# A change to a kernel

A Trainium2 kernel in raw Bass. Each change is traced through the code before it is run; then its result is given, and at the end why.

## The inputs

From the reference program:

~~~python
D_MODEL = 1024
BATCH = 1
SEQ = 1024
DEPTH = 1
GRID_W = 64
CTX_LEN = 256
EPS = 1e-6
GLA_HEADS = 4
GLA_DK = D_MODEL // 16
GLA_DV = D_MODEL // 8
GLA_QK = GLA_HEADS * GLA_DK
GLA_V = GLA_HEADS * GLA_DV
GLA_RANK = 16
GLA_TAU = 16.0
GLA_CHUNK = 16
GDN_HEADS = 4
GDN_DK = D_MODEL // 8
GDN_DV = D_MODEL // 8
GDN_QK = GDN_HEADS * GDN_DK
GDN_V = GDN_HEADS * GDN_DV
GDN_CONV_DIM = 2 * GDN_QK + GDN_V
CONV_W = 3
GDN_CHUNK = 64
D_MIX = GLA_V + GDN_V
D_FF = 4 * D_MODEL
PROJ_WIDTHS = (GLA_QK, GLA_QK, GLA_V, GLA_V, GLA_RANK, GDN_CONV_DIM, GDN_V, 2 * GDN_HEADS, 2 * GDN_HEADS)
PROJ_DIM = GLA_QK * 2 + GLA_V * 2 + GLA_RANK + GDN_CONV_DIM + GDN_V + 4 * GDN_HEADS
kernel_name = "hybrid_gla_gdn_prefix_dit"
_drawn_inputs = setup_inputs
def setup_inputs(seed: int = 0) -> dict:
    key = jax.random.key(seed)
    ks = jax.random.split(key, 20)
    f32 = jnp.float32
    def nrm(k, shape, scale):
        return jax.random.normal(k, shape, f32) * scale
    x = nrm(ks[0], (BATCH, SEQ, D_MODEL), 1.0)
    c = nrm(ks[1], (BATCH, D_MODEL), 1.0)
    ctx = nrm(ks[2], (BATCH, CTX_LEN, D_MODEL), 1.0)
    c_ctx = nrm(ks[3], (D_MODEL,), 1.0)
    w_ada = nrm(ks[4], (DEPTH, D_MODEL, 6 * D_MODEL), 0.5 * D_MODEL ** -0.5)
    b_ada = nrm(ks[5], (DEPTH, 6 * D_MODEL), 0.01)
    norm1_g = 1.0 + nrm(ks[6], (DEPTH, D_MODEL), 0.02)
    norm2_g = 1.0 + nrm(ks[7], (DEPTH, D_MODEL), 0.02)
    w_in = nrm(ks[8], (DEPTH, D_MODEL, PROJ_DIM), D_MODEL ** -0.5)
    gla_w_lr = nrm(ks[9], (DEPTH, 2, GLA_RANK, GLA_QK), GLA_RANK ** -0.5)
    gla_b_lr = nrm(ks[10], (DEPTH, 2, GLA_QK), 0.1)
    gdn_conv_w = nrm(ks[11], (DEPTH, CONV_W, GDN_CONV_DIM), CONV_W ** -0.5)
    gdn_a_log = jnp.log(jax.random.uniform(ks[12], (DEPTH, 2, GDN_HEADS), f32, 1.0, 16.0))
    dt = jnp.exp(jax.random.uniform(ks[13], (DEPTH, 2, GDN_HEADS), f32, math.log(1e-3), math.log(1e-1)))
    gdn_dt_bias = dt + jnp.log(-jnp.expm1(-dt))
    gla_norm_g = 1.0 + nrm(ks[14], (DEPTH, GLA_DV), 0.02)
    gdn_norm_g = 1.0 + nrm(ks[15], (DEPTH, GDN_DV), 0.02)
    w_out = nrm(ks[16], (DEPTH, D_MIX, D_MODEL), D_MIX ** -0.5)
    w_ff1 = nrm(ks[17], (DEPTH, D_MODEL, D_FF), D_MODEL ** -0.5)
    w_ff2 = nrm(ks[18], (DEPTH, D_FF, D_MODEL), D_FF ** -0.5)
    final_norm_g = 1.0 + nrm(ks[19], (D_MODEL,), 0.02)
    return {"x": x, "c": c, "ctx": ctx, "c_ctx": c_ctx, "w_ada": w_ada, "b_ada": b_ada,
            "norm1_g": norm1_g, "norm2_g": norm2_g, "w_in": w_in, "gla_w_lr": gla_w_lr,
            "gla_b_lr": gla_b_lr, "gdn_conv_w": gdn_conv_w, "gdn_a_log": gdn_a_log,
            "gdn_dt_bias": gdn_dt_bias, "gla_norm_g": gla_norm_g, "gdn_norm_g": gdn_norm_g,
            "w_out": w_out, "w_ff1": w_ff1, "w_ff2": w_ff2, "final_norm_g": final_norm_g}
def setup_inputs(seed=0):
    import zlib
    import numpy as np
    out = dict(_drawn_inputs(seed))
    spreads = {}
    factors = {'ctx': 3.652,
     'c_ctx': 5.712,
     'b_ada': 3.335,
     'norm1_g': 7.681,
     'norm2_g': 19.709,
     'gla_b_lr': 8.0,
     'gla_norm_g': 29.598,
     'gdn_norm_g': 29.979,
     'final_norm_g': 8.16}
    for name, (base, spread) in spreads.items():
        noise = np.random.default_rng([zlib.crc32(name.encode()), seed]).standard_normal(out[name].shape)
        drawn = base * np.exp(spread * noise) if base else spread * noise
        out[name] = __import__('jax').numpy.asarray(drawn.astype(out[name].dtype))
    for name, factor in factors.items():
        out[name] = (out[name] * factor).astype(out[name].dtype)
    return out
~~~

## The kernel

This version passes the check below. Parts that the changes do not touch are left out, as marked.

~~~python
from contextlib import ExitStack
import numpy as np
import concourse.bass as bass
from concourse import mybir
F32 = mybir.dt.float32
F32R = mybir.dt.float32r
ALU = mybir.AluOpType
ACT = mybir.ActivationFunctionType
AX = mybir.AxisListType
P = 128
D = 1024
KT = D // P
NLAT, NCTX = 1024, 256
NTOK = NLAT + NCTX
TL, TC = NLAT // P, NCTX // P
NT = TL + TC
C = 64
NH = 4
# ... lines 19 to 33 left out
class Alloc:
    def __init__(self, nc, ctx, tag=""):
        self.nc, self.ctx, self.tag, self.sems = nc, ctx, tag, []
    def sb(self, name, shape, dt=F32):
        return self.ctx.enter_context(self.nc.sbuf_tensor(name, shape, dt))
    def ps(self, name, shape, dt=F32):
        return self.ctx.enter_context(self.nc.psum_tensor(name, shape, dt))
    def sem(self, name):
        if not self.sems:
            self.ctx.callback(self.clear_sems)
        self.sems.append(self.nc.alloc_semaphore(name=self.tag + name))
        return self.sems[-1]
# ... lines 46 to 56 left out
def modulate_phase(nc, A, K, S):
    with ExitStack() as ctx:
# ... lines 59 to 62 left out
        xs = m.sb("xs", [P, NT, D])
        junk = m.sb("square", [P, D])
        wa = m.sb("wa", [P, SLOTS, NEARLY])
        rows = m.sb("rows", [P, P])
        craw = m.sb("craw", [P, 2, KT])
        modrow = m.sb("modrow", [P, 512])
        ss = m.sb("ss", [P, NT])
        var = m.sb("var", [P, NT])
        lnv = m.sb("lnv", [P, NT])
# ... lines 72 to 96 left out
        def _(sp):
# ... lines 98 to 101 left out
            def load_w(k):
                if k >= SLOTS:
                    sp.wait_ge(w_used, k - SLOTS + 1)
                sp.dma_start(wa[:, k % SLOTS], wv[:, k, 0:NEARLY]).then_inc(ld_w[k % SLOTS], 16)
# ... lines 106 to 122 left out
        def _(act):
# ... lines 124 to 127 left out
            def square(t):
                act.wait_ge(ld_x[t], 16)
                if t:
                    act.wait_ge(ss_done, t)
                act.activation(junk[:], xs[:, t], ACT.Square, accum_out=ss[:, t:t + 1]).then_inc(ss_done, 1)
            def rsqrt(s):
                t0, n = segs[s]
                act.wait_ge(var_done, s + 1)
                act.activation(lnv[:, t0:t0 + n], var[:, t0:t0 + n], ACT.Ln).then_inc(ln_done, 1)
                act.wait_ge(ln_done, s + 1)
                act.activation(rstd[:, t0:t0 + n], lnv[:, t0:t0 + n], ACT.Exp, scale=-0.5).then_inc(rstd_done, 1)
# ... lines 139 to 152 left out
        def _(dve):
# ... lines 154 to 163 left out
            def low(u):
                k, s = units[u]
                t0, n = segs[s]
                dve.wait_ge(hi_done, u + 1)
                dve.tensor_tensor(K.hlo[:, k, t0 * P:(t0 + n) * P], hf[:, u % NB, :n * P],
                                  K.hhi[:, k, t0 * P:(t0 + n) * P].bitcast(F32), ALU.subtract).then_inc(lo_dve, 1)
# ... lines 170 to 239 left out
def project_phase(nc, A, K, S):
    with ExitStack() as ctx:
        m = Alloc(nc, ctx, "proj_")
        W = 256
# ... lines 244 to 253 left out
        whi = m.sb("whi", [P, 2, KT, W], F32R)
        wlo = m.sb("wlo", [P, 2, KT, W], F32R)
# ... lines 256 to 365 left out
        def _(pool):
            pool.memset(eps[:], EPS).then_inc(init_done, 1)
            pool.memset(raT[:], 1.0).then_inc(init_done, 1)
            def store_conv(i):
                u, j = conv_tiles[i]
                head = UNITS[u][3] + j
                if kinds[i] != "v":
                    n = n_norm(i)
                    pool.wait_ge(n_done, n + 1)
                    dst = S["k"] if kinds[i] == "k" else S["q"]
# ... lines 376 to 380 left out
                if kinds[i] != "q":
                    dst, head = turned_store(i)
# ... lines 383 to 397 left out
            for u, (kind, _, _, h0) in enumerate(UNITS):
                if kind in ("ka", "qa"):
                    for j in range(2):
                        pool.wait_ge(main_out, out_by[(u, kind, j)])
                        dst = S["ga_k"] if kind == "ka" else S["ga_q"]
# ... lines 403 to 408 left out
            for u, (kind, _, _, h0) in enumerate(UNITS):
                if kind in ("va", "gate"):
                    for t in range(TL if kind == "gate" else NT):
                        pool.wait_ge(main_out, out_by[(u, kind, t)])
                        dst = (S["va"][pos_of(t), :, h0 * P:h0 * P + W] if kind == "va"
# ... lines 414 to 516 left out
        def _(dve):
# ... lines 518 to 600 left out
            for i, (u, kind, j, s) in enumerate(outs):
                if kind == "lr":
                    dve.wait_ge(lr_ln, j + 1)
                    dve.scalar_tensor_tensor(lr_x[:, j % 2], lr_x[:, j % 2], 0.0, lr_e[:],
                                             ALU.min, ALU.subtract).then_inc(lr_done, 1)
# ... lines 606 to 614 left out
                if kind == "gate":
                    late_out((u - NU + 4) * TL + j)
                if u >= 1 and i + 1 == out_by[u - 1] + 1 and u + 1 < NU:
                    split(u + 1)
            dve.wait_ge(sel_done, NLATE)
            dve.tensor_tensor(K.mod[:, 16:48, 0], ps_sq[:, 1, :NLATE], K.cols[:, 16:48], ALU.add)
        @block.tensor
        def _(pe):
            pe.wait_ge(init_done, 2)
            def late_columns(g):
# ... lines 625 to 630 left out
                for k in range(KT):
                    q = slice(32 * (k % 4), 32 * (k % 4) + 32)
                    last = pe.matmul(ps_sq[q, 2 * (g % 2), :P], K.csil[:, k, :], w[:, k, :], start=(k < 4), stop=(k >= 4))
                last.then_inc(ar_ready, 1)
            def late_turn(g):
                pe.wait_ge(ar_out, g + 1)
                pe.matmul(ps_sq[:, 1, g:g + 1], arow[:, g % 2], K.sel[:, 8:9], start=True, stop=True).then_inc(sel_done, 1)
# ... lines 638 to 674 left out
            for i, (u, kind, j, s) in enumerate(outs):
# ... lines 676 to 698 left out
                else:
                    t0, n = SEG[s]
                    cs = slice(j * P, (j + 1) * P)
                    for k in range(KT):
                        last = mm3(pe, ps_main[:, i % 3, :n], whi[:, b, k, cs], wlo[:, b, k, cs],
                                   K.hhi[:, k, t0:t0 + n], K.hlo[:, k, t0:t0 + n], k == 0, k == KT - 1)
# ... lines 705 to 711 left out
def mix_phase(nc, A, K, S):
    LAST = LEVELS - 1
# ... lines 714 to 721 stand in the diff
        gcol, egc = m.sb("gcol", [P, 2, NT, NH]), m.sb("egc", [P, 2, NT, NH])
# ... lines 723 to 732 left out
        xs, xt, ys, tt = (m.sb("gdn_" + n, [P, 2, NH, C]) for n in ("xs", "xt", "ys", "tt"))
# ... lines 734 to 738 left out
        bs = m.sb("bs", [P, 3, 2, P])
# ... lines 740 to 751 stand in the diff
        ld_kc, ld_qc = two("ld_kc"), two("ld_qc")
# ... lines 753 to 756 left out
        kk_ready, kkb_done, at_done = two("kk_ready"), two("kkb_done"), two("at_done")
        x0m_done, x0t_done, x0_ready, x0_out = two("x0m_done"), two("x0t_done"), two("x0_ready"), two("x0_out")
        y_ready, y_done, pp_ready = two("y_ready"), two("y_done"), two("pp_ready")
        x_done, xt_done = two("x_done"), two("xt_done")
        bv_done, kd_done, qd_done = m.sem("bv_done"), m.sem("kd_done"), m.sem("qd_done")
        ks_ready, qs_done, r_done, tr_ready = m.sem("ks_ready"), m.sem("qs_done"), m.sem("r_done"), m.sem("tr_ready")
        dl_done, ds_ready, sta_done, st_done = m.sem("dl_done"), m.sem("ds_ready"), two("sta_done"), two("st_done")
        o_ready, o_out = m.sem("o_ready"), two("o_out")
        b_ready, b_out = m.sem("b_ready"), m.sem("b_out")
        sub_done, exp_done, wl_done = m.sem("sub_done"), m.sem("exp_done"), m.sem("wl_done")
        sc_ready, acc_step, acc_done = two("sc_ready"), m.sem("acc_step"), two("acc_done")
        kin_sub, kin_exp, kin_done = m.sem("kin_sub"), m.sem("kin_exp"), m.sem("kin_done")
        kt_ready, kt_out = m.sem("kt_ready"), m.sem("kt_out")
        gs_ready, gs_out, scan = two("gs_ready"), two("gs_out"), m.sem("gla_scan")
# ... lines 771 to 796 left out
        def _(sp):
# ... lines 798 to 803 stand in the diff
                if lat(s):
# ... lines 805 to 810 left out
            def decays(s):
# ... lines 812 to 817 left out
                for kind, dst in ((0, ebc), (1, bbc)):
                    for d in R2:
                        r = d * NT * NH + pos(d, s) * NH
                        for c in R2:
                            sp.dma_start(dst[half(c), d], S["row"][kind, r:r + NH, half(c)].partition_broadcast(C)).then_inc(ld_rows, 16)
# ... lines 823 to 862 left out
            def step(p, r):
                if p is not None:
# ... lines 865 to 874 left out
                    if lat(p):
                        sp.wait_ge(qin_done, p - TC + 1)
# ... lines 877 to 882 stand in the diff
        def _(pool):
            pool.memset(st[:], 0.0).then_inc(init_done, 1)
            def differ(s):
                pool.wait_ge(ld_rows, 128 * (s + 1))
                for d in R2:
                    pool.tensor_tensor(ebc[:, d], ebc[:, d], gcol[:, d, pos(d, s)].unsqueeze(2).broadcast_to([P, NH, C]),
                                       ALU.subtract).then_inc(diff_done, 1)
            def weigh(s):
                pool.wait_ge(e_done, s + 1)
                pool.tensor_tensor(bbc[:], ebc[:], bbc[:], ALU.mult).then_inc(eb_done, 1)
                if lat(s):
                    pool.wait_ge(eb_done, s + 1)
                    for d in R2:
                        pool.tensor_tensor(ebc[:, d], ebc[:, d], inc_m[:, d].unsqueeze(1).broadcast_to([P, NH, C]),
                                           ALU.mult).then_inc(em_done, 1)
            def scale_tokens(s):
                pool.wait_ge(ld_vt, 64 * (s + 1))
                pool.tensor_tensor(vtn[:], vtn[:], smn[:, :, s, 1].unsqueeze(3).broadcast_to([P, 2, NH, P]),
                                   ALU.mult).then_inc(bv_done, 1)
                pool.wait_ge(ld_kt, 64 * (s + 1))
                pool.tensor_tensor(ktn[:], ktn[:], smn[:, :, s, 2].unsqueeze(3).broadcast_to([P, 2, NH, P]),
                                   ALU.mult).then_inc(kd_done, 1)
            def scale_queries(s):
# ... lines 906 to 908 left out
                pool.tensor_tensor(qc[s % 2][:], qc[s % 2][:], egb[:], ALU.mult).then_inc(qd_done, 1)
            def decay_state(s, n):
# ... lines 911 to 913 left out
                for d in R2:
                    pool.tensor_tensor(st[:, d], st[:, d], aB[:, part(d, n), d, pos(d, s)].unsqueeze(2).broadcast_to([P, NH, P]),
                                       ALU.mult).then_inc(sta_done[d], 1)
# ... lines 917 to 962 left out
        def _(act):
# ... lines 964 to 1013 left out
            def keys_out(s):
                act.wait_ge(kt_ready, s + 1)
                act.activation(kint[:].rearrange("p z a n -> p (z a n)"), pg[1][:], ACT.Copy).then_inc(kt_out, 1)
            def states_out(s, c):
                act.wait_ge(gs_ready[c], s + 1)
                act.activation(K.ga_st[:, 2 * s + c].rearrange("p z a n -> p (z a n)"), pg[1 - c][:],
                               ACT.Copy).then_inc(gs_out[c], 1)
            def linear_out(s):
                act.wait_ge(og_ready, s - TC + 1)
# ... lines 1023 to 1028 stand in the diff
                if p is not None:
                    cumulate(p)
# ... lines 1031 to 1055 left out
        def _(dve):
            dve.tensor_copy(sm[:, :, :, 1], K.beta[:]).then_inc(sm_dve, 1)
            dve.wait_ge(sm_act, 4)
            dve.scalar_tensor_tensor(sm[:, :, :, 0], egc[:], -1.0, K.beta[:], ALU.mult, ALU.mult).then_inc(sm_dve, 1)
# ... lines 1060 to 1069 left out
            def system(s):
                dve.wait_ge(eb_done, s + 1)
                for d in R2:
                    dve.wait_ge(kk_ready[d], s + 1)
                    dve.tensor_tensor(kkb[:, d], cells(pd[d]), bbc[:, d], ALU.mult).then_inc(kkb_done[d], 1)
                    if lat(s):
                        dve.wait_ge(em_done, 2 * (s - TC + 1))
                        dve.tensor_tensor(att[s % 2][:, d], cells(pd[d], 1), ebc[:, d], ALU.mult).then_inc(at_done[d], 1)
            def first_inverse(s):
                for d in R2:
                    dve.wait_ge(kkb_done[d], s + 1)
                    dve.tensor_tensor(xt[:, d], kkb[:, d], lev_m[:, 1 - d, 0].unsqueeze(1).broadcast_to([P, NH, C]),
                                      ALU.mult).then_inc(x0m_done[d], 1)
                for d in R2:
                    dve.wait_ge(x0m_done[d], s + 1)
                    dve.tensor_tensor(xt[:, d], eye[:].unsqueeze(1).broadcast_to([P, NH, C]), xt[:, d],
                                      ALU.subtract).then_inc(x0t_done[d], 1)
            def level_mask(s, lev):
                for d in R2:
                    dve.wait_ge(y_ready[d], LAST * s + lev)
                    dve.tensor_tensor(ys[:, d], cells(pd[d]), lev_m[:, d, lev].unsqueeze(1).broadcast_to([P, NH, C]),
                                      ALU.mult).then_inc(y_done[d], 1)
            def level_add(s, lev):
                for d in R2:
                    dve.wait_ge(pp_ready[d], LAST * s + lev)
                    if lev < LAST:
# ... lines 1096 to 1101 stand in the diff
                for h in range(NH):
                    dve.scalar_tensor_tensor(rr[:, h], pr[0][:, head(h)], smn[:, n, s, 0, h:h + 1], vtn[:, n, h],
                                             ALU.mult, ALU.add).then_inc(r_done, 1)
            def state(s, n):
                dve.wait_ge(ds_ready, 2 * s + n + 1)
                for d in R2:
                    dve.wait_ge(sta_done[d], 2 * s + n + 1)
                    dve.tensor_tensor(st[:, d], st[:, d], bank(pr[d]), ALU.add).then_inc(st_done[d], 1)
            def outputs(s):
                if s - TC >= TL // 2:
                    dve.wait_ge(o_ready, s - TC + 1)
                    for d in R2:
                        o = K.xo[:, pos(d, s) - TC, V_A:]
                        dve.tensor_tensor(o, o, po[d][:], ALU.add).then_inc(o_out[d], 1)
            def differ_keys(s):
                dve.wait_ge(b_out, 2 * (s + 1))
                after(dve, kt_ready, s)
                dve.tensor_tensor(kin[:].rearrange("p z a (c j) -> p z (a c) j", j=C),
                                  view(bs, 256 + C - 1, [[256 - C + 1, 2], [C, 4], [0, C]]),
                                  bs[:, 1:3].rearrange("p z a (c j) -> p z (a c) j", j=C), ALU.subtract).then_inc(kin_sub, 1)
# ... lines 1122 to 1152 left out
            def advance(s):
                for c in R2:
# ... lines 1155 to 1160 left out
                    for a in R2:
                        dve.scalar_tensor_tensor(K.ga_st[:, to, 0, a], K.ga_st[:, to - 1, 0, a], K.ga_a[:, to, 0, a:a + 1],
                                                 K.ga_st[:, to, 0, a], ALU.mult, ALU.add).then_inc(scan, 1)
            def step(p, r):
# ... lines 1165 to 1171 left out
                    residual(r, 1)
                if p is not None:
# ... lines 1174 to 1179 stand in the diff
                    if lat(p):
                        for lev in range(3):
# ... lines 1182 to 1205 left out
        def _(pe):
            pe.wait_ge(ld_mask, 16 * N_MASK)
            la = lambda d: K.gdn_la[:, d].rearrange("p t h -> p (t h)")
            for x, mask in enumerate((tri, trix)):
                for d in R2:
                    pe.matmul(pg[0][:, 80 * x + 40 * d:80 * x + 40 * d + 40], mask[:, d], la(d), start=True, stop=True)
            for c in R2:
# ... lines 1213 to 1222 stand in the diff
                pe.wait_ge(ld_kc[b], 32 * (s // 2 + 1))
                if lat(s):
# ... lines 1225 to 1246 left out
            def level_y(s, lev):
                for d in R2:
# ... lines 1249 to 1253 left out
                    for h in range(NH):
                        for c in R2:
                            last = pe.matmul(pd[d][half(c), cell(h)], kkb[half(c), d, h], xs[half(c), d, h], start=True, stop=True)
# ... lines 1257 to 1267 left out
                    last.then_inc(pp_ready[d], 1)
# ... lines 1269 to 1274 stand in the diff
                        last = pe.matmul(pr[0][half(c), head(h)], kc[s % 2][:, d, h, half(c)], st[:, d, h], start=True, stop=True)
                last.then_inc(ks_ready, 1)
            def query(s, n):
# ... lines 1278 to 1280 left out
                for h in range(NH):
                    for d in R2:
                        c = part(d, n)
                        last = pe.matmul(po[d][half(c), head(h)], qc[s % 2][:, d, h, half(c)], st[:, d, h], start=(h == 0),
# ... lines 1285 to 1425 left out
            steps(step)
# ... lines 1427 to 1451 stand in the diff
        t_ready, hi_done, lo_done = m.sem("mt_ready"), m.sem("mhi_done"), m.sem("mlo_done")
# ... lines 1453 to 1457 left out
            return TL - 1 - t
# ... lines 1459 to 1466 stand in the diff
                sp.dma_start(qs[:, t % 2], S["qin"][tile(t)]).then_inc(ld_qs[t % 2], 16)
# ... lines 1468 to 1470 left out
                sp.dma_start(gates[:, t % 2], S["gate"][tile(t)]).then_inc(ld_gates[t % 2], 16)
# ... lines 1472 to 1491 stand in the diff
            gate(2)
# ... lines 1493 to 1506 left out
        @block.gpsimd
# ... lines 1508 to 1536 stand in the diff
                    act.wait_ge(ss_done, t)
                act.activation(sq[:], K.xo[:, tile(t)], ACT.Square).then_inc(sq_done, 1)
            def rsqrt(t):
                act.wait_ge(var_done, t + 1)
                act.activation(lnv[:], var[:], ACT.Ln).then_inc(ln_done, 1)
                act.wait_ge(ln_done, t + 1)
                if t:
                    act.wait_ge(y_done, t)
                act.activation(rs[:], lnv[:], ACT.Exp, scale=-0.5).then_inc(rs_done, 1)
            def high(t):
                for i in range(2):
# ... lines 1548 to 1550 left out
                    act.activation(yhi[:, t % 2, 4 * i:4 * i + 4].rearrange("p k n -> p (k n)"), ps_t[:, i],
                                   ACT.Copy).then_inc(hi_done, 1)
            def square_x1(t):
# ... lines 1554 to 1580 stand in the diff
                if t:
                    square_x1(t - 1)
                if t + 2 < TL:
                    rsqrt(t + 2)
# ... lines 1585 to 1587 left out
            act.activation(K.x1_ln[:, 2:], K.x1_var[:, 2:], ACT.Ln).then_inc(xln_done, 1)
            act.wait_ge(xln_done, 1)
            act.activation(K.x1_rs[:, 2:], K.x1_ln[:, 2:], ACT.Exp, scale=-0.5).then_inc(xrs_done, 1)
# ... lines 1591 to 1600 stand in the diff
                dve.wait_ge(ld_xs[t % 2], 16 * (t // 2 + 1))
                dve.tensor_tensor(K.xo[:, tile(t), cs], xs[:, t % 2, cs], ps_p[:, i], ALU.add).then_inc(K.x1_done, 1)
            def add_states(t):
                dve.wait_ge(inter_ready, t + 1)
                for x in range(2):
                    o = K.xo[:, tile(t), 0:V_A].rearrange("p (a x n) -> p a x n", a=2, x=2)[:, :, x]
                    dve.tensor_tensor(o, o, ps_o[:, t % 2, x, 0:2 * P].rearrange("p (a n) -> p a n", a=2),
                                      ALU.add).then_inc(o_done, 1)
            def variance(t):
                dve.wait_ge(sq_done, t + 1)
                dve.tensor_reduce(ss[:], sq[:].rearrange("p (h n) -> p h n", n=P), AX.X, ALU.add).then_inc(ss_done, 1)
                dve.wait_ge(ss_done, t + 1)
                dve.tensor_scalar(var[:], ss[:], 1.0 / P, EPS, ALU.mult, ALU.add).then_inc(var_done, 1)
            def scale(t):
# ... lines 1615 to 1617 left out
                dve.tensor_tensor(o, o, rs[:].unsqueeze(2).broadcast_to([P, 8, P]), ALU.mult).then_inc(y_done, 1)
            def low(t):
                for i in range(2):
                    dve.wait_ge(hi_done, 2 * t + i + 1)
                    hi = yhi[:, t % 2, 4 * i:4 * i + 4].rearrange("p k n -> p (k n)")
                    dve.tensor_tensor(ylo[:, t % 2, 4 * i:4 * i + 4].rearrange("p k n -> p (k n)"), ps_t[:, i], hi.bitcast(F32),
                                      ALU.subtract).then_inc(lo_done, 1)
            def advance(to, done):
                if done:
                    dve.wait_ge(scan, done)
                for a in range(2):
                    dve.scalar_tensor_tensor(K.ga_st[:, to, 1, a], K.ga_st[:, to + 1, 1, a], K.ga_a[:, to, 1, a:a + 1],
                                             K.ga_st[:, to, 1, a], ALU.mult, ALU.add).then_inc(scan, 1)
# ... lines 1631 to 1634 left out
            def normalise():
                dve.wait_ge(xss_done, TL - 2)
                dve.tensor_scalar(K.x1_var[:, 2:], K.x1_ss[:, 2:], 1.0 / D, EPS, ALU.mult, ALU.add).then_inc(xvar_done, 1)
                dve.wait_ge(xrs_done, 1)
                for t in range(TL - 2):
# ... lines 1640 to 1642 left out
                    dve.tensor_scalar(x, x, K.x1_rs[:, tile(t):tile(t) + 1], None, ALU.mult).then_inc(xn_done, 1)
            for i in range(2 * TC - 1):
                advance(2 * TC - 2 - i, 2 * i)
# ... lines 1646 to 1670 stand in the diff
                if t + 2 < TL:
                    add_states(t + 2)
# ... lines 1673 to 1677 left out
                if t + 1 < TL:
                    low(t + 1)
                if t + 2 < TL:
                    scale(t + 2)
            normalise()
# ... lines 1683 to 1699 stand in the diff
                    cc, toks = 2 * (tile(t) + TC) + c, slice(c * C, (c + 1) * C)
                    for hd in range(NH):
                        a, x = hd // 2, hd % 2
                        r = slice(x * C, (x + 1) * C)
                        for z in range(2):
                            last = pe.matmul(ps_o[toks, t % 2, x, a * P:(a + 1) * P], qs[r, t % 2, z, a, toks],
                                             K.ga_st[r, cc - 1 if z == 0 else cc + 1, z, a], start=(z == 0), stop=(z == 1))
                last.then_inc(inter_ready, 1)
            def turn(t):
# ... lines 1709 to 1711 left out
                for i in range(2):
                    for j in range(4):
# ... lines 1714 to 1721 stand in the diff
            for t in range(TL):
                if t + 2 < TL:
                    inter(t + 2)
                pe.wait_ge(lo_done, 2 * (t + 1))
                for i in range(2):
                    cs = slice(i * 512, (i + 1) * 512)
                    if t:
# ... lines 1729 to 1736 stand in the diff
                    if i == 0 and t + 1 < TL:
                        turn(t + 1)
def mlp_phase(nc, A, K, S, out):
# ... lines 1740 to 1757 left out
    with ExitStack() as ctx:
# ... lines 1759 to 1792 left out
        sc2 = m.sb("sc2", [P, KT])
# ... lines 1794 to 1799 left out
        sc_done, var_done, ln_done, rstd_done, xn_done, t_ready = sems("sc_done var_done ln_done rstd_done xn_done t_ready")
# ... lines 1801 to 1810 left out
        ld_gain, w_gated, z_done, gss_done, gsum_done, gvar_done, gln_done, grstd_done, y_done = sems(
# ... lines 1812 to 1815 left out
        def weight(n):
            p, i = hidden[n]
            raw = w1raw[:, p % 2]
            top, low = slice(0, 4), slice(4, 8)
# ... lines 1820 to 1935 left out
        def _(act):
            act.preload_act_table_set("natural_log_exp_and_others")
            def rsqrt():
                act.wait_ge(var_done, 1)
                act.activation(K.x1_ln[:, 0:2], K.x1_var[:, 0:2], ACT.Ln).then_inc(ln_done, 1)
                act.wait_ge(ln_done, 1)
                act.activation(K.x1_rs[:, 0:2], K.x1_ln[:, 0:2], ACT.Exp, scale=-0.5).then_inc(rstd_done, 1)
# ... lines 1943 to 2131 left out
                final_rsqrt(t)
        @block.vector
        def _(dve):
            dve.tensor_scalar(sc2[:], K.mod[:, 32:40, 0], 1.0, None, ALU.add).then_inc(sc_done, 1)
            dve.wait_ge(sc_done, 1)
            dve.tensor_tensor(sc2[:], sc2[:], K.cols[:, 56:64], ALU.mult).then_inc(sc_done, 1)
            dve.tensor_scalar(K.x1_var[:, 0:2], K.x1_ss[:, 0:2], 1.0 / D, EPS, ALU.mult, ALU.add).then_inc(var_done, 1)
            def shift(u):
                k, s = units[u]
                dve.wait_ge(t_ready, u + 1)
                dve.tensor_scalar(bf[:, block_of(k, s), k % 4], ps[:, 4 + u % 4], sc2[:, k:k + 1], K.mod[:, 24 + k, 0:1],
                                  ALU.mult, ALU.add).then_inc(hf_dve, 1)
            def low_piece(i, k):
# ... lines 2145 to 2147 left out
                dve.tensor_tensor(xl[i][:, k], x, xh[i][:, k].bitcast(F32), ALU.subtract).then_inc(xk_lo, 1)
            def sum_piece(k):
# ... lines 2150 to 2153 left out
                dve.tensor_tensor(t3[:, k], bf[:, B22, k], bf[:, B12, k], ALU.subtract).then_inc(t_k, 1)
            def sum_x(out, a, b, op):
                dve.tensor_tensor(flat(out), flat(a), flat(b), op).then_inc(t_dve, 1)
            def low_x(i):
                dve.wait_ge(x_hi, x_order.index(i) + 1)
                dve.tensor_tensor(flat(xl[i][:]), flat(source[i]), flat(xh[i][:]).bitcast(F32), ALU.subtract).then_inc(x_lo, 1)
            def low_w1(n):
                p, i = hidden[n]
                dve.wait_ge(w_hi, n + 1)
                dve.tensor_tensor(w1r_lo[:, i], weight(n), w1r_hi[:, i].bitcast(F32), ALU.subtract).then_inc(w_lo, 1)
            def hidden_sums(p):
# ... lines 2165 to 2167 left out
                dve.tensor_tensor(h[4], h[0], h[1], ALU.subtract).then_inc(hs_done, 1)
                dve.wait_ge(hs_done, 4 * p + 2)
                dve.tensor_tensor(h[1], h[5], h[0], ALU.subtract).then_inc(hs_done, 1)
                dve.wait_ge(hs_done, 4 * p + 3)
                dve.tensor_tensor(h[6], h[2], h[1], ALU.subtract).then_inc(hs_done, 1)
# ... lines 2173 to 2429 left out
def masks():
    t = np.arange(P)
    same = t[:, None] // C == t[None, :] // C
    tri = np.stack([same & (t[:, None] <= t[None, :]), same & (t[:, None] >= t[None, :])], 1)
    trix = np.stack([same & (t[:, None] > t[None, :]), same & (t[:, None] < t[None, :])], 1)
    p, f = (t % C)[:, None], np.arange(C)[None, :]
    chunk = np.stack([np.repeat((t // C == c)[:, None], P, 1) for c in range(2)], 1)
# ... lines 2437 to 2445 left out
    sel = np.zeros((P, 9))
# ... lines 2447 to 2450 left out
    return {"k_ident": np.eye(P, dtype=np.float32), "k_sel": f32(sel), "k_tri": f32(tri), "k_trix": f32(trix),
            "k_chunk": f32(chunk), "k_inc": f32(inc), "k_eye": f32(p == f),
# ... lines 2453 to 2455 left out
def hybrid_block(nc, A, out):
    dram = {"k": [NT, P, NH, P], "q": [NT, P, NH, P], "kt": [NT, P, NH, P], "vt": [NT, P, NH, P],
            "ga_k": [NT, P, 2, P], "ga_q": [NT, P, 2, P], "va": [NT, P, V_A], "la": [NT, P, 512],
            "gate": [TL, P, 2 * V_A], "qin": [TL, P, 2, 2, P], "row": [3, 2 * NT * NH, P],
            "x1": [TL, P, D], "hid": [7, FF // (2 * P), P, 512]}
    S = {n: nc.dram_tensor("s_" + n, s, F32, kind=SCRATCH).ap() for n, s in dram.items()}
    K = Kept()
    with ExitStack() as ctx:
# ... lines 2464 to 2478 stand in the diff
            project_phase(nc, A, K, S)
# ... lines 2480 to 2492 stand in the diff
def kernel(**inputs):
# ... lines 2494 to 2497 left out
    arrays["x"] = arrays["x"].reshape(NLAT, D)
    arrays["ctx"] = arrays["ctx"].reshape(NCTX, D)
    for n in ("w_ada", "w_in", "gla_w_lr", "gla_b_lr", "gdn_a_log", "gdn_dt_bias", "w_out", "w_ff1", "w_ff2"):
        arrays[n] = arrays[n].reshape(arrays[n].shape[1:])
    arrays.update(masks())
    A = {n: nc.dram_tensor("in_" + n, a.shape, F32, kind="ExternalInput").ap() for n, a in arrays.items()}
    out = nc.dram_tensor("out", (NLAT, D), F32, kind="ExternalOutput").ap()
# ... lines 2505 to 2509 left out
~~~

## The check

Each version is built for the chip and then run in the instruction-level simulator with its race detector on. The run must end, and the outputs must be finite and agree with the reference within bounds. A version can fail by a data race, a semaphore race, a deadlock, NaN or inf, wrong values, a read of memory that it has not written, or a refusal by the build. The simulator fills memory that was never written with NaN and refuses most reads of bytes that still belong to an earlier tile.

## Change 1, to the kernel above

~~~diff
--- before.py
+++ after.py
@@ -714,8 +714,8 @@
     with ExitStack() as ctx:
         m = Alloc(nc, ctx, "mix_")
         R2 = range(2)
-        tri, trix = m.sb("tri", [P, 2, P]), m.sb("trix", [P, 2, P])
-        chunk = m.sb("chunk", [P, 2, P])
+        tri, kint = m.sb("tri", [P, 2, P]), m.sb("kint", [P, 2, 2, P])
+        trix, chunk = kint[:, 0], kint[:, 1]
         lev_m, inc_m = m.sb("lev_m", [P, 2, LEVELS, C]), m.sb("inc_m", [P, 2, C])
         eye, smask = m.sb("eye", [P, C]), m.sb("smask", [P, LEVELS + 1, C])
         sm = m.sb("sm", [P, 2, NT, 3, NH])
@@ -740,12 +740,14 @@
         wl = m.sb("wl", [P, 3, 2, 2, P])
         kin, qin = m.sb("kin", [P, 2, 2, P]), m.sb("qin", [P, 2, 2, P])
         atg = m.sb("atg", [P, NH, C])
-        kint = m.sb("kint", [P, 2, 2, P])
         pd = [m.ps(f"pd{d}", [P, 512]) for d in R2]
         pr = [m.ps(f"pr{d}", [P, 512]) for d in R2]
         po = [m.ps(f"po{d}", [P, 512]) for d in R2]
         pg = [m.ps(f"pg{x}", [P, 512]) for x in R2]
+        gt1, ngain = m.sb("gt1", [P, D]), m.sb("ngain", [P, 2])
         two = lambda name: [m.sem(f"{name}{d}") for d in R2]
+        ld_ngain, ld_wo, wo_scaled = m.sem("ld_ngain"), two("ld_wo"), m.sem("wo_scaled")
+        rows_done, row_out = m.sem("rows_done"), m.sem("mrow_out")
         ld_mask, init_done, g_ready = m.sem("ld_mask"), m.sem("mx_init"), m.sem("g_ready")
         sm_act, sm_dve = m.sem("sm_act"), m.sem("sm_dve")
         rt_ready, rt_out, st_row = m.sem("mrt_ready"), m.sem("mrt_out"), m.sem("st_row")
@@ -798,6 +800,10 @@
             for dst, n in ((tri, "k_tri"), (trix, "k_trix"), (chunk, "k_chunk"), (lev_m, "k_lev"), (inc_m, "k_inc"),
                            (eye, "k_eye"), (smask, "k_smask")):
                 sp.dma_start(dst[:], A[n]).then_inc(ld_mask, 16)
+            def out_weight(k):
+                if k >= 2:
+                    sp.wait_ge(wo_scaled, k - 1)
+                sp.dma_start(K.wraw[:, k], A["w_out"][k * P:(k + 1) * P]).then_inc(ld_wo[k % 2], 16)
             def keys(s):
                 b = s % 2
                 after(sp, ks_ready, 2 * (s - 1))
@@ -877,6 +883,11 @@
                         sp.dma_start(S["qin"][p - TC], qin[:]).then_inc(st_qin, 16)
                     if p + 1 < NT:
                         linear(p + 1)
+                    if p == 0:
+                        for i, n in enumerate(("gla_norm_g", "gdn_norm_g")):
+                            sp.dma_start(ngain[:, i:i + 1], A[n].rearrange("a n -> n a")).then_inc(ld_ngain, 16)
+                    if p < KT:
+                        out_weight(p)
             steps(step)
             sp.wait_ge(st_qin, 16 * TL)
         @block.gpsimd
@@ -1023,6 +1034,10 @@
                 act.activation(K.xo[:, s - TC, 0:V_A], pg[1][:], ACT.Copy).then_inc(og_out, 1)
             act.wait_ge(ld_mask, 16 * N_MASK)
             decay(0)
+            for x in range(4):
+                act.wait_ge(rows_done, x + 1)
+                dst = gt1 if x < 2 else K.gt2
+                act.activation(dst[:, (x % 2) * 512:(x % 2 + 1) * 512], (po + pr)[x][:], ACT.Copy).then_inc(row_out, 1)
             def step(p, r):
                 if r is not None:
                     delta(r, 0)
@@ -1096,6 +1111,13 @@
                         dve.tensor_tensor(xs[:, d], xs[:, d], cells(pd[d]), ALU.subtract).then_inc(x_done[d], 1)
                     dve.tensor_tensor((xt if lev < LAST else tt)[:, d], xt[:, d], cells(pd[d], 1),
                                       ALU.subtract).then_inc(xt_done[d], 1)
+            def scale_weight(k):
+                dve.wait_ge(ld_wo[k % 2], 16 * (k // 2 + 1))
+                if k == 0:
+                    dve.wait_ge(ld_ngain, 32)
+                    dve.wait_ge(row_out, 2)
+                w = K.wraw[:, k]
+                dve.scalar_tensor_tensor(w, w, ngain[:, k // NH:k // NH + 1], gt1[:], ALU.mult, ALU.mult).then_inc(wo_scaled, 1)
             def residual(s, n):
                 dve.wait_ge(ks_ready, 2 * s + n + 1)
                 dve.wait_ge(bv_done, s + 1)
@@ -1174,6 +1196,8 @@
                     differ_keys(p)
                     level_mask(p, 1)
                 if r is not None:
+                    if 2 <= r + 1 < KT + 2:
+                        scale_weight(r - 1)
                     state(r, 1)
                 if p is not None:
                     level_add(p, 1)
@@ -1213,10 +1237,20 @@
                 last = pe.matmul(pg[0][:, 160 + 80 * c:240 + 80 * c], chunk[:, c],
                                  K.gdn_la[:].rearrange("p d t h -> p (d t h)"), start=True, stop=True)
             last.then_inc(g_ready, 1)
+            def rows(x):
+                for i in range(4):
+                    c = (16 if x < 2 else 40) + 4 * (x % 2) + i
+                    last = pe.matmul((po + pr)[x][:, i * P:(i + 1) * P], K.mod[:, c, 0:1].broadcast_to([P, P]), K.ident[:],
+                                     start=True, stop=True)
+                last.then_inc(rows_done, 1)
+            rows(0)
+            rows(1)
             pe.wait_ge(sm_act, 4)
             for x, cols in enumerate((gcol, K.beta, egc)):
                 last = pe.transpose(pg[1][:80, x * P:(x + 1) * P], cols[:].rearrange("p d t h -> p (d t h)"), K.ident[:])
             last.then_inc(rt_ready, 1)
+            rows(2)
+            rows(3)
             pe.wait_ge(init_done, 1)
             def system(s):
                 b = s % 2
@@ -1269,6 +1303,8 @@
             def predict(s, n):
                 for d in R2:
                     after(pe, st_done[d], 2 * s + n)
+                if s == 0 and n == 0:
+                    pe.wait_ge(row_out, 4)
                 for h in range(NH):
                     for d in R2:
                         c = part(d, n)
@@ -1427,25 +1463,19 @@
 def merge_phase(nc, A, K, S):
     with ExitStack() as ctx:
         m = Alloc(nc, ctx, "merge_")
-        NW = 3
-        wraw = m.sb("wraw", [P, NW, D])
+        wraw = K.wraw
         whi, wlo = m.sb("wohi", [P, KT, D], F32R), m.sb("wolo", [P, KT, D], F32R)
-        gt1 = m.sb("gt1", [P, D])
-        gcol = m.sb("ngain", [P, 2])
         qs = m.sb("qs", [P, 2, 2, 2, P])
         gates = m.sb("gates", [P, 2, D])
-        xs = m.sb("mxs", [P, 2, D])
+        xs, sq_x1 = wraw[:, 0:2], wraw[:, 2:4]
         sq = m.sb("msq", [P, D])
-        ss, var, lnv, rs = (m.sb(n, [P, 8]) for n in ("mss", "mvar", "mlnv", "mrs"))
+        ss, var, lnv, rs = (K.spare[:, 32 + 8 * i:40 + 8 * i] for i in range(4))
         yhi, ylo = m.sb("yhi", [P, 2, KT, P], F32R), m.sb("ylo", [P, 2, KT, P], F32R)
         ps_o = m.ps("mps_o", [P, 2, 2, 512])
         ps_t = m.ps("mps_t", [P, 2, 512])
         ps_p = m.ps("mps_p", [P, 2, 512])
-        row_bank = [ps_p[:, 0], ps_p[:, 1], ps_o[:, 1, 0], ps_o[:, 1, 1]]
-        ld_wo, ld_gain = [m.sem(f"ld_wo{b}") for b in range(NW)], m.sem("ld_gain")
         ld_qs, ld_gates, ld_xs = ([m.sem(f"{n}{b}") for b in range(2)] for n in ("ld_qs", "ld_gates", "ld_xs"))
-        rows_done, row_out = m.sem("rows_done"), m.sem("mrow_out")
-        wo_scaled, wo_hi, wo_lo = m.sem("wo_scaled"), m.sem("wo_hi"), m.sem("wo_lo")
+        wo_hi, wo_lo_pool, wo_lo_dve = m.sem("wo_hi"), m.sem("wo_lo_pool"), m.sem("wo_lo_dve")
         inter_ready, o_done, sq_done, ss_done = m.sem("inter_ready"), m.sem("mo_done"), m.sem("msq_done"), m.sem("mss_done")
         var_done, ln_done, rs_done = m.sem("mvar_done"), m.sem("mln_done"), m.sem("mrs_done")
         gated, y_done = m.sem("gated"), m.sem("my_done")
@@ -1459,8 +1489,6 @@
         block = ctx.enter_context(nc.Block())
         @block.sync
         def _(sp):
-            for i, n in enumerate(("gla_norm_g", "gdn_norm_g")):
-                sp.dma_start(gcol[:, i:i + 1], A[n].rearrange("a n -> n a")).then_inc(ld_gain, 16)
             def states_query(t):
                 if t >= 2:
                     sp.wait_ge(inter_ready, t - 1)
@@ -1472,20 +1500,15 @@
             def load_x(t):
                 if t >= 2:
                     sp.wait_ge(K.x1_done, 2 * (t - 1))
+                elif t == 0:
+                    sp.wait_ge(wo_lo_dve, 1)
+                else:
+                    sp.wait_ge(wo_lo_pool, 1)
                 sp.dma_start(xs[:, t % 2], A["x"][tile(t) * P:(tile(t) + 1) * P]).then_inc(ld_xs[t % 2], 16)
-            def load_w(k):
-                if k >= NW:
-                    sp.wait_ge(wo_lo, k - NW + 1)
-                sp.dma_start(wraw[:, k % NW], A["w_out"][k * P:(k + 1) * P]).then_inc(ld_wo[k % NW], 16)
             states_query(0)
-            load_w(0)
             gate(0)
             states_query(1)
-            load_w(1)
-            load_w(2)
             gate(1)
-            for k in range(NW, KT):
-                load_w(k)
             load_x(0)
             load_x(1)
             states_query(2)
@@ -1508,29 +1531,23 @@
         def _(pool):
             def low_w(k):
                 pool.wait_ge(wo_hi, k + 1)
-                pool.tensor_tensor(wlo[:, k], wraw[:, k % NW], whi[:, k].bitcast(F32), ALU.subtract).then_inc(wo_lo, 1)
+                pool.tensor_tensor(wlo[:, k], wraw[:, k], whi[:, k].bitcast(F32), ALU.subtract).then_inc(wo_lo_pool, 1)
             def gate(t):
                 pool.wait_ge(ld_gates[t % 2], 16 * (t // 2 + 1))
                 pool.wait_ge(sq_done, t + 1)
                 pool.tensor_tensor(K.xo[:, tile(t)], K.xo[:, tile(t)], gates[:, t % 2], ALU.mult).then_inc(gated, 1)
-            low_w(0)
             low_w(1)
-            low_w(2)
             gate(0)
             low_w(3)
-            low_w(4)
             low_w(5)
             gate(1)
-            low_w(6)
-            low_w(7)
             for t in range(2, TL):
                 gate(t)
         @block.scalar
         def _(act):
             act.preload_act_table_set("natural_log_exp_and_others")
             def high_w(k):
-                act.wait_ge(wo_scaled, k + 1)
-                act.activation(whi[:, k], wraw[:, k % NW], ACT.Copy).then_inc(wo_hi, 1)
+                act.activation(whi[:, k], wraw[:, k], ACT.Copy).then_inc(wo_hi, 1)
             def square(t):
                 act.wait_ge(o_done, 2 * (t + 1))
                 if t:
@@ -1554,27 +1571,23 @@
                 act.wait_ge(K.x1_done, 2 * (t + 1))
                 if t:
                     act.wait_ge(xss_done, t)
+                else:
+                    act.wait_ge(wo_lo_dve, 2)
+                    act.wait_ge(wo_lo_pool, 2)
                 act.activation(sq_x1[:, t % 2], K.xo[:, tile(t)], ACT.Square,
                                accum_out=K.x1_ss[:, tile(t):tile(t) + 1]).then_inc(xss_done, 1)
-            sq_x1 = wraw
-            for r in range(4):
-                act.wait_ge(rows_done, r + 1)
-                dst = gt1 if r < 2 else K.gt2
-                act.activation(dst[:, (r % 2) * 512:(r % 2 + 1) * 512], row_bank[r], ACT.Copy).then_inc(row_out, 1)
-            high_w(0)
+            for k in range(3):
+                high_w(k)
             square(0)
-            high_w(1)
-            high_w(2)
+            high_w(3)
             rsqrt(0)
-            high_w(3)
-            square(1)
             high_w(4)
             high_w(5)
-            rsqrt(1)
+            square(1)
             high_w(6)
             high_w(7)
+            rsqrt(1)
             high(0)
-            act.wait_ge(wo_lo, KT)
             for t in range(TL):
                 if t + 2 < TL:
                     square(t + 2)
@@ -1591,10 +1604,9 @@
             square_x1(TL - 1)
         @block.vector
         def _(dve):
-            def scale_w(k):
-                dve.wait_ge(ld_wo[k % NW], 16 * (k // NW + 1))
-                w = wraw[:, k % NW]
-                dve.scalar_tensor_tensor(w, w, gcol[:, k // NH:k // NH + 1], gt1[:], ALU.mult, ALU.mult).then_inc(wo_scaled, 1)
+            def low_w(k):
+                dve.wait_ge(wo_hi, k + 1)
+                dve.tensor_tensor(wlo[:, k], wraw[:, k], whi[:, k].bitcast(F32), ALU.subtract).then_inc(wo_lo_dve, 1)
             def output(t, i):
                 cs = slice(i * 512, (i + 1) * 512)
                 dve.wait_ge(p_ready, 2 * t + i + 1)
@@ -1646,25 +1658,20 @@
             dve.wait_ge(scan, CTX_SCANS - 1)
             dve.tensor_copy(K.ga_st[:, 2 * NT, 1], K.ga_st[:, 0, 1]).then_inc(scan, 1)
             states(0)
-            dve.wait_ge(ld_gain, 32)
-            dve.wait_ge(row_out, 2)
-            scale_w(0)
+            low_w(0)
             add_states(0)
             states(1)
-            scale_w(1)
+            low_w(2)
             variance(0)
-            scale_w(2)
             add_states(1)
-            scale_w(3)
             scale(0)
-            scale_w(4)
+            low_w(4)
             variance(1)
+            low_w(6)
+            low(0)
+            low_w(7)
             states(2)
-            scale_w(5)
-            scale_w(6)
             scale(1)
-            scale_w(7)
-            low(0)
             for t in range(TL):
                 if t:
                     output(t - 1, 1)
@@ -1683,17 +1690,9 @@
             output(TL - 1, 1)
         @block.tensor
         def _(pe):
-            def rows(r):
-                for i in range(4):
-                    c = (16 if r < 2 else 40) + 4 * (r % 2) + i
-                    last = pe.matmul(row_bank[r][:, i * P:(i + 1) * P], K.mod[:, c, 0:1].broadcast_to([P, P]), K.ident[:],
-                                     start=True, stop=True)
-                last.then_inc(rows_done, 1)
             def inter(t):
                 pe.wait_ge(scan, CTX_SCANS + 2 * (2 * NT - 1 - 2 * (tile(t) + TC)))
                 pe.wait_ge(ld_qs[t % 2], 16 * (t // 2 + 1))
-                if t == 1:
-                    pe.wait_ge(row_out, 4)
                 if t >= 2:
                     pe.wait_ge(o_done, 2 * (t - 1))
                 for c in range(2):
@@ -1714,8 +1713,6 @@
                         last = pe.transpose(ps_t[:, i, j * P:(j + 1) * P],
                                             K.xo[:, tile(t), (4 * i + j) * P:(4 * i + j + 1) * P], K.ident[:])
                     last.then_inc(t_ready, 1)
-            for r in range(4):
-                rows(r)
             inter(0)
             inter(1)
             turn(0)
@@ -1729,8 +1726,10 @@
                         pe.wait_ge(K.x1_done, 2 * (t - 1) + i + 1)
                     for k in range(KT):
                         if t == 0 and i == 0:
-                            pe.wait_ge(row_out, 2)
-                            pe.wait_ge(wo_lo, k + 1)
+                            if k in (1, 3, 5):
+                                pe.wait_ge(wo_lo_pool, (k + 1) // 2)
+                            else:
+                                pe.wait_ge(wo_lo_dve, (0, 2, 4, 6, 7).index(k) + 1)
                         last = mm3(pe, ps_p[:, i], yhi[:, t % 2, k], ylo[:, t % 2, k], whi[:, k, cs], wlo[:, k, cs],
                                    k == 0, k == KT - 1)
                     last.then_inc(p_ready, 1)
@@ -2464,15 +2463,15 @@
         m = Alloc(nc, ctx)
         K.stored = ctx.enter_context(nc.semaphore("stored"))
         K.ident = m.sb("ident", [P, P])
-        K.ones = m.sb("ones", [P, P])
-        K.cols = m.sb("cols", [P, 100])
         K.mod = m.sb("mod", [P, 48, 2])
-        K.csil = m.sb("csil", [P, KT, 32])
-        K.sel = m.sb("sel", [P, 9])
         K.gdn_la = m.sb("gdn_la", [P, 2, NT, NH])
         K.beta = m.sb("beta", [P, 2, NT, NH])
         with ExitStack() as ctx_h:
             mh = Alloc(nc, ctx_h)
+            K.ones = mh.sb("ones", [P, P])
+            K.cols = mh.sb("cols", [P, 100])
+            K.csil = mh.sb("csil", [P, KT, 32])
+            K.sel = mh.sb("sel", [P, 9])
             K.hhi = mh.sb("hhi", [P, KT, NTOK], F32R)
             K.hlo = mh.sb("hlo", [P, KT, NTOK], F32R)
             modulate_phase(nc, A, K, S)
@@ -2480,13 +2479,15 @@
         K.gt2 = m.sb("gt2", [P, D])
         K.x1_done = ctx.enter_context(nc.semaphore("x1_done"))
         K.x1_saved = [ctx.enter_context(nc.semaphore(f"x1_saved{h}")) for h in range(3)]
-        K.x1_ss, K.x1_var, K.x1_ln, K.x1_rs = (m.sb(n, [P, TL]) for n in ("x1_ss", "x1_var", "x1_ln", "x1_rs"))
+        K.spare = K.gdn_la[:].rearrange("p d t h -> p (d t h)")
+        K.x1_ss, K.x1_var, K.x1_ln, K.x1_rs = (K.spare[:, TL * i:TL * (i + 1)] for i in range(4))
         K.ctx_xo = ExitStack()
         K.xo = Alloc(nc, K.ctx_xo).sb("xo", [P, TL, D])
         with ExitStack() as ctx_s:
             ms = Alloc(nc, ctx_s)
             K.ga_st = ms.sb("ga_st", [P, 2 * NT + 1, 2, 2, P])
             K.ga_a = ms.sb("ga_a", [P, 2 * NT, 2, 2])
+            K.wraw = ms.sb("wraw", [P, KT, D])
             mix_phase(nc, A, K, S)
             merge_phase(nc, A, K, S)
         mlp_phase(nc, A, K, S, out)
~~~

### Trace

1. Hunks in order.
- Mix allocation: `trix` and `chunk` become halves of `kint`.
- New SBUF `gt1`, `ngain`; new semaphores `ld_ngain`, `ld_wo`, `wo_scaled`, `rows_done`, `row_out`.
- Mix sync: `out_weight(k)` loads `K.wraw[:, k]`, called for p = 0..7; gains load at p = 0.
- Mix scalar: four copies from `po + pr` into `gt1` and `K.gt2`.
- Mix vector: `scale_weight(r - 1)`.
- Mix tensor: `rows(0..3)`, and a wait `row_out >= 4` in the first `predict`.
- Merge: `wraw = K.wraw`; `xs` and `sq_x1` are slots 0:2 and 2:4; small statistics move into `K.spare`; `wo_lo` splits into a pool and a dve semaphore; the loads, scalings and rows go away.
- `hybrid_block`: `K.ones`, `K.cols`, `K.csil`, `K.sel` move from `m` to `mh`; `K.x1_*` become views of `K.gdn_la`; `K.wraw` is allocated beside `K.ga_st`.

2. `kint` aliasing. Can `keys_out` overwrite masks that are still needed? The printed readers of `trix` and `chunk` are PE matmuls ahead of `g_ready`. `keys_out(s)` does `act.wait_ge(kt_ready, s + 1)`, which PE work later in the program raises. The Trainium skill's TensorE page says matmuls start and complete in program order, so the mask reads are over. The slice `kint[:, 0]` has shape [P, 2, P], as the mask DMA requires. This closes.

3. Row banks. `rows(0)` and `rows(1)` write `po[0]`, `po[1]`; `rows(2)` and `rows(3)` write `pr[0]`, `pr[1]`. Each is a separate 2 KiB bank, and four 128-column writes fill 512 fp32. Scalar waits `rows_done` 1, 2, 3, 4 before copying x = 0..3, so it reads a bank PE has finished. The first `predict` holds `pr[0]` with `pe.wait_ge(row_out, 4)`, and queries come later on PE. `K.mod` columns 16..23 and 40..47 come from the end of the project phase. The operands are SBUF for PE and PSUM for ACT, which is legal. One point depends on lines left out: where ACT raises `sm_act`, which PE needs between `rows(1)` and `rows(2)`. The call to `decay(0)` comes before the copies, and nothing printed places a `sm_act` increment after them.

4. `out_weight` against `scale_weight`. The test `2 <= r + 1 < KT + 2` admits r = 1..8, giving k = 0..7. First: k = 0 waits `ld_wo[0] >= 16`, gains 32, `row_out >= 2`. Middle: k = 4 waits `ld_wo[0] >= 48`. Last: k = 7 waits `ld_wo[1] >= 64`.
On sync, `out_weight(2)` waits `wo_scaled >= 1`, meaning k = 0 has landed and been used. So two DMAs never share one `ld_wo` semaphore in flight, which is the DMA page's warning. `out_weight(7)` waits `wo_scaled >= 6`, that is k = 5, the previous user of the odd semaphore. For a hang, DVE at k = 0 would need a sync load issued after `out_weight(2)`; weight 0 was issued at p = 0. If `steps` pairs p with r = p - 1, DVE reaches k = 0 at p = 2, so sync is released. The body of `steps` is not printed.

5. Merge counts. DVE does `low_w` for 0, 2, 4, 6, 7 and the pool for 1, 3, 5. PE's first group waits dve 1, 2, 3, 4, 5 for k = 0, 2, 4, 6, 7 and pool 1, 2, 3 for k = 1, 3, 5. These agree. `load_x(0)` overwrites slot 0 after `wo_lo_dve >= 1`; `load_x(1)` overwrites slot 1 after `wo_lo_pool >= 1`. Those subtractions follow `wo_hi`, so ACT's read is over too. `sq_x1` covers slots 2 and 3, guarded by dve 2 and pool 2. Closed by those waits.

6. Merge order for a cycle. ACT: high 0, 1, 2, square 0, high 3, rsqrt 0, high 4, 5, square 1, high 6, 7, rsqrt 1, `high(0)`. DVE: `low_w(0)`, add 0, `low_w(2)`, variance 0, add 1, scale 0, `low_w(4)`, variance 1, `low_w(6)`, `low(0)`, `low_w(7)`. `rsqrt(0)` needs variance 0, which needs `square(0)`, already issued. `low_w(4)` needs `wo_hi >= 5`, whose producer comes after `rsqrt(0)`, itself satisfied. `rsqrt(1)` needs variance 1, which needs `square(1)`, before `high_w(6)`. `low(0)` needs `high(0)`, after `rsqrt(1)`. `low_w(7)` needs `wo_hi >= 8`, issued before `high(0)`. The pool's `low_w(3)` and `low_w(5)` find their values at `wo_hi` 4 and 6. No cycle.

7. Spare views. `K.gdn_la` holds 2 × 10 × 4 = 80 floats. The `x1_*` views take 0..31 and `ss`, `var`, `lnv`, `rs` take 32..63. The printed readers of `gdn_la` are the PE matmuls at the start of mix. The tensor stays in `m`, so it outlives merge and reaches `mlp_phase`. Closed by the sizes.

8. Lifetimes of the moved tensors. Who reads them after `ctx_h` closes? `K.sel` and `K.csil` have printed readers in project. `K.cols` has one in project, `K.cols[:, 16:48]`, and another in `mlp_phase`, untouched by the diff: `dve.tensor_tensor(sc2[:], sc2[:], K.cols[:, 56:64], ALU.mult)`. That phase runs as `mlp_phase(nc, A, K, S, out)`, outside `ctx_h`. Before the change `K.cols` sat in `m`, alive to the end. Now its bytes are released before `K.gt2` is allocated. No line in the diff copies columns 56:64 elsewhere or moves this read.

9. What lies there? If space is handed out stack-wise, `ones` takes bytes 0..511 from the end of `beta` and `cols` takes 512..911. Columns 56:64 are then bytes 736..767. `K.gt2`, 4096 bytes, is the next tensor in `m` and starts at the same base, so the read returns `gt2` floats 184..191. Those were written in mix by `act.activation(dst[:, ...])` with the gate row, finite and equal on every partition. Were the allocator to place things otherwise, large tensors of mix, merge or mlp cover the region just as well, and only an untouched region would leave the old values.

10. Effect. `sc2` is (1 + modulation) times this factor, and `shift` multiplies every MLP input by `sc2[:, k:k + 1]`. By position the factor is the second norm gain, drawn around 19.7; the gate row is made from products of scale about 0.5 plus a small bias. The MLP input would be wrong by more than an order of magnitude. The write of `gt2` happens in an earlier phase and `gt2` stays allocated for the mlp, so neither a race nor NaN is the natural symptom.

11. Space: mix gains 32 KiB for `K.wraw` and 4 KiB for `gt1`, and gives back about 4 KiB; the total cannot be formed from the printed lines.

12. Weighing. Semaphores, banks and merge ordering hold. The stale `K.cols` read is met on every schedule, at the mlp's start. The likeliest symptom is finite wrong output; a refusal of the read as foreign memory is the next possibility, then lack of space.

Verdict before the run: it gives wrong values (chance of passing: 6 in 100).

### Result

The version read memory that it had not written, or went out of bounds.

~~~text
RuntimeError: Attempt to read data for sbuf tensor cols (id: 11) accessed memory that's potentially conflicting with
  - gt2 (line 38, 
~~~

## Trying a fix

Step 8 found it: `cols` (id 11) is now allocated from `mh`, released before `K.gt2`, while `mlp_phase` still reads `K.cols[:, 56:64]`. The message, cut after `line 38,`, names `gt2`, as step 9 placed it. The columns must outlive `ctx_h`, so `K.cols` returns to `m`.

~~~diff
--- before.py
+++ after.py
@@ -2464,4 +2464,5 @@
         K.stored = ctx.enter_context(nc.semaphore("stored"))
         K.ident = m.sb("ident", [P, P])
+        K.cols = m.sb("cols", [P, 100])
         K.mod = m.sb("mod", [P, 48, 2])
         K.gdn_la = m.sb("gdn_la", [P, 2, NT, NH])
@@ -2470,5 +2471,4 @@
             mh = Alloc(nc, ctx_h)
             K.ones = mh.sb("ones", [P, P])
-            K.cols = mh.sb("cols", [P, 100])
             K.csil = mh.sb("csil", [P, KT, 32])
             K.sel = mh.sb("sel", [P, 9])
~~~

`K.cols` now keeps its own bytes until the mlp has read the norm gain, so the overlap with `gt2` goes away. It costs 400 bytes per partition in every later phase, and the free space cannot be totalled from the printed lines. `K.ones`, `K.csil` and `K.sel` stay in `mh`; a reader of one of them in a left-out line of the mlp could still show. Both risks look smaller than the chance of a pass. Chance of passing: 77 in 100.

The patched version was refused by the build.

~~~text
AssertionError: ran out of SBUF while allocating tensor ylo (dt.float32r[128, 2, 8, 128]); need 8192B, have 7808B (base=221536, top=229344)
  line 2506, in kernel: hybrid_block(nc, A, out)
  line 2492, in hybrid_block: merge_phase(nc, A, K, S)
  line 1473, in merge_phase: yhi, ylo = m.sb("yhi", [P, 2, KT, P], F32R), m.sb("ylo", [P, 2, KT, P], F32R)
  line 38, in sb: return self.ctx.enter_context(self.nc.sbuf_tensor(name, shape, dt))
~~~

### A second try, on top of the first

The first try named the right cause, but its patch fell short. Keeping all of `cols` leaves 7808 bytes for `ylo` in `merge_phase`, which needs 8192: 384 short. `cols` is 100 floats, 400 bytes, and the earlier run passed this allocation without it, so moving it out of `m` was what made room for `K.wraw`. The printed mlp read needs only eight of its columns, 56:64. One repair keeps those past `ctx_h` without new bytes and puts `K.cols` back in `mh`. `K.mod` has room: columns 0:16 are neither written nor read by any printed line from `project_phase` on, and are likely used up in `modulate_phase`. So the vector engine copies the gain into `K.mod[:, 0:8, 0]` at the end of `project_phase`, and the mlp reads it there.

~~~diff
--- before.py
+++ after.py
@@ -619,4 +619,5 @@
             dve.wait_ge(sel_done, NLATE)
             dve.tensor_tensor(K.mod[:, 16:48, 0], ps_sq[:, 1, :NLATE], K.cols[:, 16:48], ALU.add)
+            dve.tensor_copy(K.mod[:, 0:8, 0], K.cols[:, 56:64])
         @block.tensor
         def _(pe):
@@ -2134,5 +2135,5 @@
             dve.tensor_scalar(sc2[:], K.mod[:, 32:40, 0], 1.0, None, ALU.add).then_inc(sc_done, 1)
             dve.wait_ge(sc_done, 1)
-            dve.tensor_tensor(sc2[:], sc2[:], K.cols[:, 56:64], ALU.mult).then_inc(sc_done, 1)
+            dve.tensor_tensor(sc2[:], sc2[:], K.mod[:, 0:8, 0], ALU.mult).then_inc(sc_done, 1)
             dve.tensor_scalar(K.x1_var[:, 0:2], K.x1_ss[:, 0:2], 1.0 / D, EPS, ALU.mult, ALU.add).then_inc(var_done, 1)
             def shift(u):
@@ -2464,5 +2465,4 @@
         K.stored = ctx.enter_context(nc.semaphore("stored"))
         K.ident = m.sb("ident", [P, P])
-        K.cols = m.sb("cols", [P, 100])
         K.mod = m.sb("mod", [P, 48, 2])
         K.gdn_la = m.sb("gdn_la", [P, 2, NT, NH])
@@ -2471,4 +2471,5 @@
             mh = Alloc(nc, ctx_h)
             K.ones = mh.sb("ones", [P, P])
+            K.cols = mh.sb("cols", [P, 100])
             K.csil = mh.sb("csil", [P, KT, 32])
             K.sel = mh.sb("sel", [P, 9])
~~~

The memory layout is again the one that the first run built, so `ylo` fits. The copy stands beside the existing write of `K.mod`, which later phases already read across the block's end, and it touches other columns. The gain therefore reaches `sc2` unchanged. What remains is a left-out reader of `K.cols`, `K.ones` or an early modulation column after its bytes are given up, which would fail with a similar message or with wrong values. Chance of passing: 80 in 100.

The patched version passed the check.

The run confirms that eight kept columns suffice and that no checked read needs the rest of `cols` after `ctx_h`; no chip ran the patched version. The patch cures the fault, giving up the early modulation columns 0:8. Their being free was a guess at left-out lines. "was what made room for `K.wraw`" is too strong: `ones`, `csil` and `sel` moved too, and the statistics became views.

## Why change 1 failed

The deciding rule is the code's lifetime scope together with the check's refusal to read bytes that another tensor owns. Before the change `cols` sat in `m`, alive to the end. The second rule is the build's: all live SBUF tensors must fit together. A chip would be harmed by the first fault too (not run): the mix scalar copies fill `gt2`, so `sc2` would be multiplied by gate values, given the overlap reported.

The trace in hindsight. Steps 8 to 10 reached the real cause. Under the stack-wise assumption of step 9, its bytes 736 to 767 and floats 184 to 191 hold on a recount.

Step 12 went wrong. It put "finite wrong output" first and made the refusal "the next possibility". It followed the values a chip would compute and did not see that the check's refusal at that read comes first. The check states that the simulator "refuses most reads of bytes that still belong to an earlier tile"; here the bytes belong to the later `gt2`, and the run shows that such a read is refused too. The read comes before any output is compared, so the refusal precedes any wrong value.

Step 12's doubt about space did not decide this version, which was built and ran. Step 11 was right to leave the total open: the first try, which kept all of `cols`, ended 384 bytes short. The other counts stand: `ld_wo` at 16, 48 and 64, the five `wo_lo_dve` values, and the 64 of 80 floats in `K.spare`.

To carry over. When a tensor moves into a narrower allocation scope, search every later phase for its name; and when a checked read of it survives the scope and a later tensor has written its bytes by then, forecast the checker's refusal at that read before any wrong value downstream. Where space is tight, keep only the part that the read needs.
